# A change to a kernel

A Trainium2 kernel in raw Bass. Each change is traced through the code before it is run; then its result is given, and at the end why.

## The inputs

From the reference program:

~~~python
D_MODEL = 1024
BATCH = 1
SEQ = 256
DEPTH = 2
DEC_BATCH = 8
DEC_SEQ = 4
PAST_LEN = 1024
PAGE_SIZE = 128
N_AB = (DEPTH + 1) // 2
N_C = DEPTH // 2
MLA_HEADS = 8
Q_LORA = 384
KV_LORA = 256
NOPE_DIM = 64
ROPE_DIM = 32
QK_DIM = NOPE_DIM + ROPE_DIM
V_DIM = 64
ROPE_THETA = 10000.0
Q_BLOCK = 128
GLA_HEADS = 4
GLA_DK = 128
GLA_DV = 128
GLA_GATE_RANK = 16
GLA_TAU = 16.0
GLA_CHUNK = 64
S5_GROUP = 16
S5_GROUPS = D_MODEL // S5_GROUP
S5_STATE = 64
DT_MIN = 0.001
DT_MAX = 0.1
D_FF = 4 * D_MODEL
PLE_DIM = 256
EPS = 1e-6
IN_SPLITS = (Q_LORA, KV_LORA, ROPE_DIM, GLA_HEADS * GLA_DK, GLA_HEADS * GLA_DK,
             GLA_HEADS * GLA_DV, GLA_GATE_RANK, GLA_HEADS * GLA_DV)
IN_AB = sum(IN_SPLITS)
MIX_AB = MLA_HEADS * V_DIM + GLA_HEADS * GLA_DV
kernel_name = 'mla_gla_s5_hybrid_step'
~~~

The reference program's inputs, by name, type and shape:

~~~text
x_prompt: float32 [1, 256, 1024]
x_sample: float32 [8, 4, 1024]
cache_ckv: float32 [1, 80, 128, 256]
cache_kpe: float32 [1, 80, 128, 32]
state_gla: float32 [1, 8, 4, 128, 128]
state_s5_re: float32 [1, 8, 64, 64]
state_s5_im: float32 [1, 8, 64, 64]
page_table: int32 [8, 8]
p_prompt: float32 [2, 1, 256, 256]
p_sample: float32 [2, 8, 4, 256]
g_norm_ab: float32 [1, 1024]
w_in_ab: float32 [1, 1024, 2736]
g_qlat: float32 [1, 384]
w_uq: float32 [1, 384, 768]
g_kvlat: float32 [1, 256]
w_ukv: float32 [1, 256, 1024]
g_qh: float32 [1, 96]
g_kh: float32 [1, 96]
w_gla_a2: float32 [1, 16, 512]
b_gla_a: float32 [1, 512]
g_gla_o: float32 [1, 128]
w_out_ab: float32 [1, 1024, 1024]
g_norm_c: float32 [1, 1024]
s5_a_re: float32 [1, 64, 64]
s5_a_im: float32 [1, 64, 64]
s5_log_dt: float32 [1, 64]
s5_b_re: float32 [1, 64, 64, 16]
s5_b_im: float32 [1, 64, 64, 16]
s5_c_re: float32 [1, 64, 16, 64]
s5_c_im: float32 [1, 64, 16, 64]
s5_d: float32 [1, 1024]
w_glu: float32 [1, 1024, 2048]
g_norm_mlp: float32 [2, 1024]
w_up: float32 [2, 1024, 4096]
w_down: float32 [2, 4096, 1024]
g_norm_ple: float32 [2, 1024]
w_ple_gate: float32 [2, 1024, 1024]
w_ple_proj: float32 [2, 256, 1024]
~~~

## The kernel

This version passes the check below. Parts that the changes do not touch are left out, as marked.

~~~python
from contextlib import ExitStack
import numpy as np
import concourse.bass as bass
from concourse import mybir
F32 = mybir.dt.float32
I32 = mybir.dt.int32
ALU = mybir.AluOpType
ACT = mybir.ActivationFunctionType
AX = mybir.AxisListType
P = 128
D, DB = 1024, 8
TP, NS, TS = 256, 8, 4
# ... lines 13 to 16 left out
QB, KB = 3, 2
# ... lines 18 to 24 left out
SB = 32
J = TP // TS + NS
JP = TP // TS
# ... lines 28 to 32 left out
UNITS = (["cq01", "cq2kv0", "kv1x"] + ["gq0", "gq1", "gk0", "gk1", "gv0", "gv1", "gr0", "gr1"]
# ... lines 34 to 37 left out
U = {n: i for i, n in enumerate(UNITS)}
def lay(sizes):
    at, out = 0, {}
# ... lines 41 to 44 left out
CONST, NCONST = lay([("ident", 128), ("tri", 128), ("tri4", 32), ("causal", 384), ("newmask", 32),
                     ("perm", 128), ("cosN", T), ("sinN", T), ("cosC", 256), ("sinC", 256), ("page4", 4),
                     ("seqmask", 8)])
PARAM, NPARAM = lay([("g_ab", 8), ("g_mlp0", 8), ("g_ple0", 8), ("g_c", 8), ("g_mlp1", 8), ("g_ple1", 8),
# ... lines 49 to 57 left out
class Groups:
    def __init__(self):
        self.of = {}
        self.order = {"main": 0, "side": 0}
        self.freed = [0] * 8
    def add(self, name, kind, readers=1):
        n = self.order[kind]
        bank = n % 4 + (4 if kind == "side" else 0)
        self.of[name] = (kind, bank, n + 1, self.freed[bank], readers)
        self.order[kind] += 1
        self.freed[bank] += readers
def plan():
    g = Groups()
    side = lambda name, r=1: g.add(name, "side", r)
    main = lambda name, r=1: g.add(name, "main", r)
# ... lines 73 to 85 left out
        for tt in range(3):
# ... lines 87 to 102 left out
    for tt in range(2):
# ... lines 104 to 121 left out
    for tt in range(3):
# ... lines 123 to 146 left out
    main("ol0", 2)
    pairs(26, NP)
    side("mT1")
    side("mB1", 2)
    side("l1")
    main("ol1", 2)
    side("oa")
    for i in range(8):
        main(("out", i))
# ... lines 156 to 165 stand in the diff
        side(("ss", 1 + 3 * L))
        for i in range(FB):
            main(("up", L, i), 2)
        if L == 0:
            for i in range(8):
                side(("G", i), 4)
            for i in range(16):
                side(("BT", i))
        for i in range(8):
            main(("down", L, i))
        side(("ss", 2 + 3 * L))
        for i in range(8):
            main(("proj", L, i))
            main(("gate", L, i), 1)
    return g
def program(nc, ins, outs):
    g = plan()
    ctx = ExitStack()
    with ctx:
        sb = lambda name, n, dt=F32: ctx.enter_context(nc.sbuf_tensor(name, [P, n], dt))
        sem = lambda name: ctx.enter_context(nc.semaphore(name))
        ring = [sb(f"ring{i}", UNIT) for i in range(RING)]
        hT = sb("hT", DB * T)
        nT = sb("nT", DB * T)
        sq = sb("sq", 4 * T)
        rs = sb("rs", T)
        const = sb("const", NCONST)
        par = sb("par", NPARAM)
        ones = sb("ones", 4 * P)
        pT = sb("pT", 2 * T)
        eps = sb("eps", 1)
        table = sb("table", NS * NPG, I32)
        table2 = sb("table2", NS * NPG, I32)
        arena = sb("arena", NARENA)
        tmp = sb("tmp", 600)
        PS = [ctx.enter_context(nc.psum_tensor(f"ps{i}", [P, 512], F32)) for i in range(8)]
        def view(buf, offset, size, **shape):
            v = buf[:, offset:offset + size]
            if shape:
                keys = list(shape)
                v = v.rearrange("p (" + " ".join(keys) + ") -> p " + " ".join(keys), **{k: shape[k] for k in keys})
            return v
        ab = lambda name, **s: view(arena, *AB[name], **s)
        s5 = lambda name, **s: view(arena, *S5A[name], **s)
        cst = lambda name, **s: view(const, *CONST[name], **s)
        prm = lambda name, **s: view(par, *PARAM[name], **s)
        bc = lambda ap, shape: ap.broadcast_to(shape)
        h3 = view(hT, 0, DB * T, b=DB, t=T)
        n3 = view(nT, 0, DB * T, b=DB, t=T)
# ... lines 215 to 230 left out
        S = ab("S", k=NPG, b=NS, c=32)
# ... lines 232 to 253 left out
        at = kto
# ... lines 255 to 283 left out
        mix = n3
        Bre, Bim = s5("Bre", s=SB, i=4, c=32), s5("Bim", s=SB, i=4, c=32)
        Cre, Cim = s5("Cre", s=SB, i=5, c=32), s5("Cim", s=SB, i=5, c=32)
        toep = s5("toep", s=SB, i=4, c=32)
        a2 = s5("a2", f=FB, t=T)
        to0, a20, b0 = S5A["toep"][0], S5A["a2"][0], S5A["Bre"][0]
        braw = [view(arena, to0 + 512 * i, 512, s=SB, c=16) for i in range(2)]
# ... lines 291 to 308 stand in the diff
         unstack_in, out_done) = sems("const_in params_in x_in w_in lin_in p_in0 p_in1 kpe_in table_in wukT_in s5raw_in x0_in "
                                      "stack_in unstack_in out_done")
        main_ready, side_ready, sumsq_step, atto_half, cpage_used = sems("main_ready side_ready sumsq_step atto_half cpage_used")
        dve_step, act_step = sems("dve_step act_step")
        (ones_set, ga_one, qbd_zero, s5_zero, toep_zero, sq_ready, n_ready, cqn_ready, ckvn_ready, kpeg_ready, kpe_squared, kper_ready, qh_ready, kh_ready,
# ... lines 314 to 325 stand in the diff
        page_in = [sem(f"page_in{i}") for i in range(4)]
        table2_in = sem("table2_in")
        cpage_in = [sem(f"cpage_in{i}") for i in range(SLOTS)]
        evacuated = [sem(f"evacuated{i}") for i in range(8)]
        block = ctx.enter_context(nc.Block())
        def result(eng, name):
            kind, bank, n = g.of[name][:3]
            eng.wait_ge(main_ready if kind == "main" else side_ready, n)
            return PS[bank]
        def bank_of(name):
            return evacuated[g.of[name][1]]
        def copied(eng, name, n=None):
            _, bank, _, before, readers = g.of[name]
            eng.wait_ge(evacuated[bank], before + (readers if n is None else n))
        def unit_done(u):
            n = UNITS[u]
            last = {"cq01": "cq1", "cq2kv0": "ckv0", "kv1x": "ga"}.get(n)
            if last is None:
# ... lines 344 to 351 left out
                elif n[:4] == "down":
                    last = ("down", int(n[4]), int(n[6:]) // 2)
                elif n[:4] == "proj":
                    last = ("proj", int(n[4]), 7)
                elif n[:4] == "gate":
                    last = ("gate", int(n[4]), 2 * int(n[6:]) + 1)
# ... lines 358 to 363 stand in the diff
            sp.dma_start(par[:, :], ins["param"]).then_inc(params_in, 16)
            sp.dma_start(hT[:, :], ins["x"]).then_inc(x_in, 16)
            sp.dma_start(table2[0:1, :], ins["table"]).then_inc(table2_in, 16)
            def weights(lo, hi):
                for u in range(lo, hi):
                    if u >= RING:
                        sp.wait_ge(main_ready, unit_done(u - RING))
                    sp.dma_start(ring[u % RING][:, :], ins["stream"][u]).then_inc(unit_in[u % RING], 16)
            def page(n):
                return sp.value_load(table2[0:1, n:n + 1], min_val=0, max_val=POOL - 1)
            def page_pairs(lo, hi):
                for p in range(lo, hi):
                    if p >= 4:
                        sp.wait_ge(side_ready, g.of[("sc", p - 4)][2])
                    for j in range(2):
                        sp.dma_start(pages[:, p % 4, j].rearrange("p k n -> p (k n)"),
                                     ins["ckvT"][bass.ds(page(2 * p + j), 1)].rearrange("o p n -> (o p) n")).then_inc(page_in[p % 4], 16)
            def value_pages(lo, hi):
                for n in range(lo, hi):
                    m = n - SLOTS
                    if m >= 0:
                        sp.wait_ge(cpage_used, m + 1 if m < 31 else m)
                    if m >= 31:
                        sp.wait_ge(main_ready, g.of["ol0"][2])
                    sp.dma_start(cpages[:, n % SLOTS], ins["ckv"][bass.ds(page(n), 1)].rearrange("o p n -> (o p) n")).then_inc(cpage_in[n % SLOTS], 16)
            first = U["up0_0"] + 1
            weights(0, first)
            sp.wait_ge(table2_in, 16)
            sp.wait_ge(main_ready, g.of["kpss"][2])
            page_pairs(0, 22)
            sp.wait_ge(gmix_ready, GH)
            copied(sp, ("su", GH - 1, 1))
            value_pages(0, SLOTS)
            page_pairs(22, 30)
# ... lines 398 to 404 stand in the diff
                pool.memset(ones[:, i * P:(i + 1) * P], v).then_inc(ones_set, 1)
            pool.memset(eps[:, :], EPS).then_inc(ones_set, 1)
            pool.memset(ga[0:32, :], 1.0).then_inc(ga_one, 1)
            pool.memset(ab("qbd"), 0.0).then_inc(qbd_zero, 1)
            pool.memset(ab("qpe"), 0.0).then_inc(qbd_zero, 1)
            pool.dma_start(table[0:1, :], ins["table"]).then_inc(table_in, 16)
# ... lines 411 to 413 left out
            for i in range(NG):
                for j in range(4):
                    pg = page(i // 2, 4 * (i % 2) + j)
                    pool.dma_start(kpe[32 * j:32 * j + 32, i, :], ins["kpeT"][bass.ds(pg, 1)].rearrange("o p k -> (o p) k")).then_inc(kpe_in, 16)
            pool.dma_start(arena[:, 0:AB["cqn"][0]], ins["wu"]).then_inc(w_in, 16)
            pool.dma_start(arena[:, So + 1024:So + 2048], ins["wukT"]).then_inc(wukT_in, 16)
            pool.dma_start(lin[0:17, :], ins["lin"]).then_inc(lin_in, 16)
            pool.dma_start(pT[:, :], ins["p"][0]).then_inc(p_in0, 16)
            pool.wait_ge(ckvn_ready, 1)
            pool.dma_start(outs["ckv"], ab("ckvn")).then_inc(out_done, 16)
            copied(pool, "kpe")
            pool.dma_start(outs["kpe"], kpen[64:96, :]).then_inc(out_done, 16)
            pool.wait_ge(main_ready, g.of[("att", H - 1)][2])
            for h in range(GH + 1):
                if h >= 2:
                    copied(pool, ("su", h - 2, 0))
                    copied(pool, ("su", h - 2, 1))
                    pool.dma_start(outs["gla_s"][h - 2], s0[h % 2].rearrange("p b v -> p (b v)")).then_inc(s0_out[h % 2], 16)
                if h < GH:
                    if h >= 2:
                        pool.wait_ge(s0_out[h % 2], 16 * (h // 2))
                    pool.dma_start(s0[h % 2].rearrange("p b v -> p (b v)"), ins["s0"][h]).then_inc(s0_in[h % 2], 16)
            for h in range(GH):
                copied(pool, ("gs", h, 1))
            for h in range(GH):
                pool.dma_start(outs["gla_p"][h], st[:, h, 3]).then_inc(out_done, 16)
            copied(pool, ("su", GH - 1, 0))
            copied(pool, ("su", GH - 1, 1))
            pool.dma_start(outs["gla_s"][GH - 1], s0[(GH - 1) % 2].rearrange("p b v -> p (b v)")).then_inc(s0_out[(GH - 1) % 2], 16)
            copied(pool, "oa")
            pool.wait_ge(out_done, 16 * (2 + GH))
            for i in range(2):
                pool.wait_ge(s0_out[i], 16 * GH // 2)
            for i, n in enumerate(("b_re", "b_im")):
                pool.dma_start(arena[:, to0 + 512 * i:to0 + 512 * i + 512], ins[n]).then_inc(s5raw_in, 16)
            for i, n in enumerate(("c_re", "c_im")):
                pool.dma_start(arena[:, to0 + 1024 + 512 * i:to0 + 1536 + 512 * i], ins[n]).then_inc(s5raw_in, 16)
# ... lines 451 to 474 stand in the diff
        @block.tensor
        def _(pe):
            def bank(name):
                _, b, _, before, _ = g.of[name]
                if before:
                    pe.wait_ge(evacuated[b], before)
                return PS[b]
            def ready(ins, name):
                ins.then_inc(main_ready if g.of[name][0] == "main" else side_ready, 1)
            def unit(name):
                u = U[name]
                pe.wait_ge(unit_in[u % RING], 16 * (u // RING + 1))
                return ring[u % RING]
            def sumsq(k):
                ps = bank(("ss", k))
                for b in range(DB):
                    pe.wait_ge(sq_ready, 8 * k + b + 1)
# ... lines 492 to 496 left out
            def project(name, w, col, m, width, rhs, wait=None, base=0, off=0, blocks=DB, last=True, first=True):
# ... lines 498 to 506 left out
            def norm_wait(k):
                return lambda b: pe.wait_ge(n_ready, 8 * k + b + 1)
# ... lines 509 to 586 left out
            ident = cst("ident")
# ... lines 588 to 594 left out
            for h in range(H):
                mm = pe.matmul(ps[0:TN, h * TN:h * TN + TN], kh[0:QK, h, TP:T], qh[0:QK, h, TP:T], start=h == 0, stop=h == H - 1,
                               skip_group_check=True)
# ... lines 598 to 625 left out
            for q in range(4):
                for k in range(KB):
                    at = (q * KB + k) * 64
# ... lines 629 to 696 left out
            for h in range(GH):
# ... lines 698 to 709 left out
                for c in range(1, NCH):
                    mm = pe.matmul(ps[:, GC * c:GC * c + GC], st[:, h, c - 1], qb[:, h, GC * c:GC * c + GC], start=False, stop=c == NCH - 1,
                                   skip_group_check=True)
# ... lines 713 to 731 left out
            def weighted_values(c):
# ... lines 733 to 741 left out
                for n in range(32 * c, 32 * c + 32):
                    pe.wait_ge(cpage_in[n % SLOTS], 16 * (n // SLOTS + 1))
                    b, kk = n // NPG, n % NPG
                    for k in range(KB):
                        at = P * k + 32 * (b - 4 * c)
# ... lines 747 to 793 left out
            def s5_matrices():
                pe.wait_ge(b_copied, 16)
                pe.wait_ge(c_copied, 20)
                for i in range(8):
                    ps = bank(("G", i))
                    for s in range(4):
                        for n, (bm, cm) in enumerate(((Bre, Cre), (Bim, Cim))):
                            blk = 4 * i + s
# ... lines 802 to 810 left out
            def ple(L):
# ... lines 812 to 814 left out
                for i in range(8):
                    project(("proj", L, i), wp, P * i, P, D, lambda k: p3[:, k], blocks=2)
                    if i % 2 == 0:
                        w = unit(f"gate{L}_{i // 2}")
                    project(("gate", L, i), w, P * (i % 2), P, 256, nk, norm_wait(2 + 3 * L) if i == 0 else None)
            mlp(0)
            ple(0)
            sumsq(3)
# ... lines 823 to 829 stand in the diff
                        blk = 2 * i + s
# ... lines 831 to 849 stand in the diff
                project(("glu_a", i), w, 0, P, 256, nk)
                project(("glu_g", i), w, P, P, 256, nk)
            mlp(1)
            ple(1)
        @block.scalar
        def _(act):
            step = [0]
            def link(ins):
                step[0] += 1
                ins.then_inc(act_step, 1)
                act.wait_ge(act_step, step[0])
            def squares(k):
                for b in range(DB):
# ... lines 863 to 870 left out
                    act.activation(sq3[:, b % 4], h3[:, b], ACT.Square).then_inc(sq_ready, 1)
# ... lines 872 to 885 left out
            act.activation(kpen[64:96, :], ps[64:96, 0:T], ACT.Copy).then_inc(bank_of("kpe"), 1)
            ps = result(act, "ga")
            act.wait_ge(ga_one, 1)
            act.activation(ga[0:16, :], ps[0:16, 0:T], ACT.Copy).then_inc(bank_of("ga"), 1)
            copied(act, "kpe")
            act.activation(sq96k[64:96], bc(kpen[64:96, :].unsqueeze(1), [32, H, T]), ACT.Square).then_inc(kpe_squared, 1)
            rsqrt(tA, "cqss", scale=1.0 / (QB * P))
            rsqrt(tB, "ckvss", scale=1.0 / (KB * P))
            for i in range(GH):
                ps = result(act, ("gq", i))
                act.activation(gq[:, i], ps[:, 0:T], ACT.Copy, scale=float(GD) ** -0.5).then_inc(bank_of(("gq", i)), 1)
# ... lines 897 to 912 left out
            for tt in range(2):
                ps = result(act, ("v", tt))
                act.activation(vtok[:, tt], ps[:, :], ACT.Copy).then_inc(bank_of(("v", tt)), 1)
            ps = result(act, "ctok")
            act.activation(ab("ctok")[0:TN, :], ps[0:TN, 0:256], ACT.Copy).then_inc(bank_of("ctok"), 1)
# ... lines 918 to 928 left out
            for h in range(H):
# ... lines 930 to 936 left out
                if h >= 2:
                    if h % 2 == 0:
                        act.wait_ge(atto_half, h // 2)
                    else:
                        act.wait_ge(main_ready, g.of[("atto", (h - 2) // 2)][2])
                act.activation(pTt[:, h % 2], ps[:, 0:384], ACT.Copy).then_inc(bank_of(("attT", h)), 1)
# ... lines 943 to 959 left out
            for h in range(GH):
                ps = result(act, ("ktok", h))
                act.activation(ktok[:, h, 0:TP], ps[:, 0:TP], ACT.Copy).then_inc(bank_of(("ktok", h)), 1)
                act.activation(ktok[0:TN, h, TP:384], ps[0:TN, TP:384], ACT.Copy).then_inc(bank_of(("ktok", h)), 1)
# ... lines 964 to 977 left out
            def weights(c):
                copied(act, f"mB{c}")
                act.activation(S[:, :, 4 * c:4 * c + 4], S[:, :, 4 * c:4 * c + 4], ACT.Exp, scale=SCALE).then_inc(p_all, 1)
                new = ab("snew")[0:TN, P * c:P * c + P]
                act.activation(new, new, ACT.Exp, scale=SCALE).then_inc(p_all, 1)
# ... lines 983 to 1003 left out
            act.wait_ge(out_done, 16 * (2 + GH))
            act.activation(cf(0), prm("log_dt"), ACT.Exp).then_inc(s5_exp, 1)
# ... lines 1006 to 1008 left out
            act.activation(cf(4), cf(1), ACT.Exp).then_inc(s5_sin, 1)
            act.activation(cf(5), cf(2), ACT.Sin).then_inc(s5_sin, 1)
            act.activation(cf(6), cf(2), ACT.Sin, scale=0.5).then_inc(s5_sin, 1)
            table_with_exp_and_ln()
            act.wait_ge(s5_zero, 1)
            for e in range(4):
# ... lines 1015 to 1018 left out
                for r, dst in enumerate((Bre, Bim)):
                    for half in range(2):
                        lo = 64 * half
                        act.activation(dst[lo:lo + 64, :, 3 - e, 16 * half:16 * half + 16], src[r][lo:lo + 64], ACT.Copy).then_inc(b_copied, 1)
# ... lines 1023 to 1035 left out
            for i in range(8):
                ps = result(act, ("G", i))
                copied(act, ("G", i), 2)
                for k in (2, 3):
                    act.activation(toep[32 * k:32 * k + 32, 4 * i:4 * i + 4, k:4], ps[0:32, :].rearrange("p (s i c) -> p s i c", s=4, i=4)[:, :, 0:4 - k],
                                   ACT.Copy).then_inc(bank_of(("G", i)), 1)
            for i in range(0, 16, 2):
                ps = result(act, ("BT", i))
                act.activation(Bre[:, 2 * i:2 * i + 4].rearrange("p s i c -> p (s i c)"), ps[:, :], ACT.Copy).then_inc(bank_of(("BT", i)), 1)
            squares(2)
            rsqrt(rs[:, :], ("ss", 2))
# ... lines 1047 to 1060 stand in the diff
            rsqrt(rs[:, :], ("ss", 4))
            for i in range(FB):
                relu(1, i)
            squares(5)
            rsqrt(rs[:, :], ("ss", 5))
            gates(16, [("gate", 1, i) for i in range(8)])
        @block.vector
        def _(dve):
            step = [0]
            V = nc.vector
            def link(ins):
                step[0] += 1
                ins.then_inc(dve_step, 1)
                dve.wait_ge(dve_step, step[0])
            def norm(k, gain):
                copied(dve, ("ss", k))
                for b in range(DB):
# ... lines 1078 to 1081 left out
                    V.scalar_tensor_tensor(o, x, gain[:, b:b + 1], r, ALU.mult, ALU.mult).then_inc(n_ready, 1)
# ... lines 1083 to 1085 left out
            for i in range(3):
                ps = result(dve, f"cq{i}")
                copied(dve, f"cq{i}", 1)
                V.tensor_scalar(cqn[:, i], ps[:, 0:T], prm("g_qlat")[:, i:i + 1], None, ALU.mult).then_inc(bank_of(f"cq{i}"), 1)
            for i in range(2):
                ps = result(dve, f"ckv{i}")
                copied(dve, f"ckv{i}", 1)
                V.tensor_scalar(ckvn[:, i], ps[:, 0:T], prm("g_kvlat")[:, i:i + 1], None, ALU.mult).then_inc(bank_of(f"ckv{i}"), 1)
            for name, n, x, done in (("cqss", QB, cqn, cqn_ready), ("ckvss", KB, ckvn, ckvn_ready)):
                copied(dve, name)
                V.tensor_tensor(x, x, bc((tA if n == QB else tB).unsqueeze(1), [P, n, T]), ALU.mult).then_inc(done, 1)
# ... lines 1097 to 1107 left out
            V.tensor_scalar(ab("kpe"), ab("kpe"), prm("g_kpe"), None, ALU.mult).then_inc(ckpe_scaled, 1)
            dve.wait_ge(ckpe_scaled, 1)
            kpc = ab("kpe", c=4, b=2, n=256)
            for c in range(4):
# ... lines 1112 to 1114 left out
                V.tensor_tensor(krt[:, c % 2], ps[:, :].rearrange("p (b n) -> p b n", b=2), bc(cst("sinC").unsqueeze(1), [P, 2, 256]), ALU.mult).then_inc(bank_of(("krotc", c)), 1)
                link(V.tensor_tensor(kpc[:, c], kpc[:, c], bc(cst("cosC").unsqueeze(1), [P, 2, 256]), ALU.mult))
                copied(dve, ("krotc", c))
                V.tensor_tensor(kpc[:, c], kpc[:, c], krt[:, c % 2], ALU.add).then_inc(ckpe_ready, 1)
# ... lines 1119 to 1124 left out
            for h in range(H):
                ps = result(dve, ("q", h))
                copied(dve, ("q", h), 1)
                V.tensor_scalar(qh[0:QK, h], ps[0:QK, 0:T], prm("g_qh")[0:QK], None, ALU.mult).then_inc(bank_of(("q", h)), 1)
            copied(dve, "kpe")
            V.tensor_scalar(kh[64:96, 0], kpen[64:96, :], prm("g_kh")[64:96], None, ALU.mult).then_inc(kpeg_ready, 1)
            for h in range(H):
                ps = result(dve, ("k", h))
                copied(dve, ("k", h), 1)
                V.tensor_scalar(kh[0:NOPE, h], ps[0:NOPE, 0:T], prm("g_kh")[0:NOPE], None, ALU.mult).then_inc(bank_of(("k", h)), 1)
# ... lines 1135 to 1154 left out
            V.tensor_tensor(kh[64:96], r96[64:96], bc(tB[64:96].unsqueeze(1), [32, H, T]), ALU.mult).then_inc(kh_ready, 1)
# ... lines 1156 to 1168 left out
            for h in range(H):
                V.tensor_tensor(snew[0:TN, :, h], ps[0:TN, TN * h:TN * h + TN].rearrange("p (b t) -> p b t", t=TS), nm, ALU.add).then_inc(bank_of("snew"), 1)
            def key_sums(lo, hi):
                for p in range(lo, hi):
                    b, k = p // 4, 2 * (p % 4)
                    for j in range(2):
                        copied(dve, ("ke", p, j))
                        V.tensor_reduce(ssq[:, (k + j) * NS + b], ksq[:, j], AX.X, ALU.add).then_inc(ksum_ready, 1)
# ... lines 1177 to 1231 left out
            for h in range(GH):
                for c in range(NCH):
                    name = ("gs", h, c % 2)
                    ps = result(dve, name)
                    add = ps[:, P * (c // 2):P * (c // 2) + P]
# ... lines 1237 to 1242 left out
            for h in range(GH):
# ... lines 1244 to 1249 left out
                V.tensor_scalar(ogt[:, h], ps[:, 0:T], prm("g_o"), None, ALU.mult).then_inc(bank_of(("go", h)), 1)
# ... lines 1251 to 1256 left out
                for c in range(2):
                    ps = result(dve, ("su", h, c))
                    V.tensor_tensor(s0[h % 2][:, 4 * c:4 * c + 4], s0[h % 2][:, 4 * c:4 * c + 4], ps[:, :].rearrange("p (b v) -> p b v", v=GD),
                                    ALU.add).then_inc(bank_of(("su", h, c)), 1)
            def four(x, c):
                return x[:, :, 4 * c:4 * c + 4]
            def key_squares(c):
# ... lines 1264 to 1266 left out
                ss = ssq.rearrange("p (k b) h -> p k b h", b=NS)
                kp = kpss.rearrange("p (k b) -> p k b", b=NS)
                V.tensor_tensor(four(ss, c), four(ss, c), bc(four(kp, c).unsqueeze(3), [P, NPG, 4, H]), ALU.add).then_inc(ssq_ready, 1)
# ... lines 1270 to 1279 left out
            def maxima(c):
                ps = result(dve, f"mT{c}")
                V.tensor_reduce(stat[:, c:c + 1], ps[:, 0:P], AX.X, ALU.max).then_inc(bank_of(f"mT{c}"), 1)
                copied(dve, f"mT{c}")
                V.tensor_scalar(diag[:, P * c:P * c + P], cst("ident"), stat[:, c:c + 1], None, ALU.mult).then_inc(diag_ready, 1)
            def less_maxima(c):
                ps = result(dve, f"mB{c}")
                Sc = four(S, c).rearrange("p k b c -> p k (b c)")
                V.tensor_tensor(Sc, Sc, bc(ps[:, 0:P].unsqueeze(1), [P, NPG, P]), ALU.subtract).then_inc(bank_of(f"mB{c}"), 1)
                new = ab("snew")[0:TN, P * c:P * c + P]
                V.tensor_tensor(new, new, ps[0:TN, 0:P], ALU.subtract).then_inc(bank_of(f"mB{c}"), 1)
# ... lines 1291 to 1317 left out
            def add_to_h(names):
                for i, n in enumerate(names):
                    ps = result(dve, n)
                    V.tensor_tensor(h3[:, i], h3[:, i], ps[:, 0:T], ALU.add).then_inc(bank_of(n), 1)
# ... lines 1322 to 1326 left out
            def gated(base, values, gates, permuted=False):
                for i in range(8):
# ... lines 1329 to 1338 left out
                    V.tensor_tensor(h, h, x, ALU.add).then_inc(h_gated, 1)
            add_to_h([("out", i) for i in range(8)])
            norm(1, prm("g_mlp0"))
            def s5_prepare():
# ... lines 1343 to 1347 left out
                t0, t1 = tA[:, 0:32], tA[:, 32:64]
# ... lines 1349 to 1356 left out
                V.tensor_scalar(cf(2), cf(2), 3.1415925, -3.1415925, ALU.min, ALU.max).then_inc(s5_angle, 1)
                up(0, range(0, 2))
                dve.wait_ge(s5_sin, 3)
                tt(cf(6), cf(6), cf(6), ALU.mult)
                link(V.tensor_scalar(cf(6), cf(6), -2.0, 1.0, ALU.mult, ALU.add))
                lr, li, l2r, l2i, l4r, l4i = (cf(i) for i in range(7, 13))
                tt(lr, cf(4), cf(6), ALU.mult)
                tt(li, cf(4), cf(5), ALU.mult)
                for (pr, pi), (xr, xi) in (((l2r, l2i), (lr, li)), ((l4r, l4i), (l2r, l2i))):
                    tt(t0, xr, xr, ALU.mult)
                    tt(t1, xi, xi, ALU.mult)
                    tt(pr, t0, t1, ALU.subtract)
                    tt(t0, xr, xi, ALU.mult)
                    tt(pi, t0, t0, ALU.add)
                for i, (x, s) in enumerate(((l4r, 1.0), (l4i, -1.0), (l4i, 1.0), (l4r, 1.0))):
                    link(V.tensor_scalar(cf(16 + i), x, s, None, ALU.mult))
                tt(t0, are, are, ALU.mult)
                tt(t1, aim, aim, ALU.mult)
                tt(cf(13), t0, t1, ALU.add)
                link(V.reciprocal(cf(13), cf(13)))
                link(V.tensor_scalar(cf(14), lr, -1.0, None, ALU.add))
                tt(t0, cf(14), are, ALU.mult)
                tt(t1, li, aim, ALU.mult)
                tt(cf(15), t0, t1, ALU.add)
                tt(cf(15), cf(15), cf(13), ALU.mult)
                tt(t0, li, are, ALU.mult)
                tt(t1, cf(14), aim, ALU.mult)
                tt(t0, t0, t1, ALU.subtract)
                tt(cf(14), t0, cf(13), ALU.mult)
                def cmul(out, x, cr, ci, done):
                    cr, ci = (bc(c.unsqueeze(2), [P, SB, 16]) for c in (cr, ci))
# ... lines 1388 to 1392 left out
                    V.tensor_tensor(out[1], t16[0], t16[1], ALU.add).then_inc(done, 1)
# ... lines 1394 to 1402 left out
                V.tensor_copy(t0[:, 0:1], cf(0)[:, 0:1]).then_inc(c_power, 1)
# ... lines 1404 to 1410 left out
                    up(0, range(10 + 2 * e, 12 + 2 * e))
            s5_prepare()
            up(0, range(20, FB))
            dve.wait_ge(toep_zero, 1)
            for i in range(8):
                ps = result(dve, ("G", i))
# ... lines 1417 to 1422 stand in the diff
            add_to_h([("down", 0, i) for i in range(8)])
# ... lines 1424 to 1454 stand in the diff
            up(1, range(FB))
            add_to_h([("down", 1, i) for i in range(8)])
            norm(5, prm("g_ple1"))
            gated(16, [("proj", 1, i) for i in range(8)], [("gate", 1, i) for i in range(8)])
def constants():
    c = np.zeros((P, NCONST), np.float32)
    def put(name, rows, a):
        at, n = CONST[name]
        c[rows, at:at + n] = a
    p = np.arange(P)
    put("ident", slice(None), np.eye(P))
    put("tri", slice(None), (p[:, None] <= p[None, :]) & (p[:, None] // GC == p[None, :] // GC))
# ... lines 1467 to 1492 left out
def arrays(a):
# ... lines 1494 to 1503 left out
    at = np.cumsum([0, 384, 256, 32, 512, 512, 512, 16, 512])
# ... lines 1505 to 1538 left out
    put("s5_d", np.tile(a["s5_d"][0].reshape(SB, 32).T, (4, 1)))
# ... lines 1540 to 1546 left out
    states = lambda w: w.reshape(SB, P, 16).transpose(1, 0, 2).reshape(P, -1)
    r = {
        "const": constants(), "param": par, "x": blocks(x.T), "stream": np.stack(stream),
        "table": a["page_table"].reshape(1, -1),
        "wu": np.concatenate(wu, 1),
        "p": np.stack([blocks(np.concatenate([a["p_prompt"][i][0], a["p_sample"][i].reshape(TN, -1)], 0).T) for i in range(2)]),
        "kpeT": a["cache_kpe"][0].transpose(0, 2, 1),
        "ckvT": a["cache_ckv"][0].reshape(pool, PAGE, KB, P).transpose(0, 3, 2, 1).reshape(pool, P, KB * PAGE),
        "ckv": a["cache_ckv"][0],
        "lin": np.concatenate([a["w_gla_a2"][0], a["b_gla_a"]], 0),
        "wukT": ukv[:, :, :NOPE].reshape(256, 4, P).transpose(2, 1, 0).reshape(P, -1),
# ... lines 1558 to 1564 stand in the diff
        "s5_p": (P, 64), "s5_s": (P, 512)}
def kernel(**inputs):
    import concourse.bacc as bacc
    from concourse.bass_utils import run_bass_kernel_spmd
    nc = bacc.Bacc("TRN2", target_bir_lowering=False, num_devices=1)
    data = arrays(inputs)
    ins = {k: nc.dram_tensor(f"in_{k}", v.shape, mybir.dt.from_np(v.dtype), kind="ExternalInput").ap() for k, v in data.items()}
    outs = {k: nc.dram_tensor(f"out_{k}", s, F32, kind="ExternalOutput").ap() for k, s in OUTS.items()}
    program(nc, ins, outs)
    got = run_bass_kernel_spmd(nc, [{f"in_{k}": v for k, v in data.items()}], core_ids=[0]).results[0]
    got = {k: np.asarray(got[f"out_{k}"]) for k in OUTS}
    def tokens(m, b):
# ... lines 1577 to 1585 left out
~~~

## The check

Each version is built for the chip and then run in the instruction-level simulator with its race detector on. The run must end, and the outputs must be finite and agree with the reference within bounds. A version can fail by a data race, a semaphore race, a deadlock, NaN or inf, wrong values, a read of memory that it has not written, or a refusal by the build. The simulator fills memory that was never written with NaN and refuses most reads of bytes that still belong to an earlier tile. The race detector takes semaphore waits and drains, with what follows from them, as order. Queue order serves between TensorE's matmuls and transposes, except in the row-tile case below; on another engine it does not order a compute instruction's write after an earlier compute instruction's read, whatever the distance. It also counts as data races, when nothing orders them, two engines on one PSUM bank and 32-partition quadrant, reads included; two matmuls from different row tiles of one tiling mode into one bank and quadrant; and two Pool instructions in which different Q7 cores both read or both write the same 16 partitions, the cores being counted from each operand's start partition. A wait on an engine's compute instruction covers its earlier compute instructions. Most reads of SBUF or PSUM bytes last written under another tensor's name are refused, padding included.

## Change 1, to the kernel above

~~~diff
--- before.py
+++ after.py
@@ -156,10 +156,12 @@
     for L in range(2):
         if L == 1:
             side(("ss", 3))
-            for i in range(16):
-                main(("v5", i))
-            for i in range(8):
-                main(("y5", i))
+            for i in range(-3, 8):
+                for j in range(2):
+                    if i + 3 < 8:
+                        main(("v5", 2 * i + 6 + j), 4)
+                if i >= 0:
+                    main(("y5", i))
             for i in range(8):
                 main(("glu_a", i))
                 main(("glu_g", i))
@@ -291,18 +293,23 @@
         craw = [view(arena, to0 + 1024 + 512 * i, 512, s=SB, c=16) for i in range(2)]
         cur = [view(arena, to0 + 2048 + 512 * i, 512, s=SB, c=16) for i in range(2)]
         t16 = [view(arena, to0 + 3072 + 512 * i, 512, s=SB, c=16) for i in range(2)]
-        vb = view(arena, a20, J * 64, j=J, r=2, s=SB)
-        ustk = view(arena, a20 + J * 64, SB * J, s=SB, j=J)
-        X = view(arena, b0, 2 * SB * J, r=2, s=SB, j=J)
+        ustk = view(arena, a20, SB * J, s=SB, j=J)
+        to = a20 + SB * J
+        rcos, rsin, mag = (view(arena, to + SB * JP * i, SB * JP, s=SB, j=JP) for i in range(3))
+        rt = [view(arena, to + SB * JP * 2 + 1024 * i, 1024) for i in range(2)]
+        vs0 = to + 3 * SB * JP
+        vs = view(arena, vs0, 512, r=2, s=SB, b=NS)
+        fin0 = vs0 + 512
+        fin = view(arena, fin0, 64, r=2, s=SB)
+        X = view(arena, b0, 2 * SB * 128, r=2, s=SB, j=128)
+        x0v = view(pT, 0, 512, r=2, s=SB, b=NS)
+        zq = [view(nT, 512 * i, 512, r=2, s=4, j=JP) for i in range(2)]
+        zs = [view(nT, 1024 + 512 * i, 512, r=2, s=4, j=JP) for i in range(2)]
+        zt = view(tmp, 0, 512, r=2, s=4, j=JP)
+        pq = [view(sq, 512 * i, 512, r=2, s=4, j=JP) for i in range(2)]
+        xt = view(sq, 0, 1024, o=2, r=2, s=SB, b=NS)
         coef = s5("coef")
         cf = lambda i: coef[:, 32 * i:32 * (i + 1)]
-        xs0 = a20 + J * 64 + SB * J
-        fin0 = xs0 + 512 + 1024
-        prod = view(arena, fin0 + 64, 128, o=2, r=2, s=SB)
-        fin = view(arena, fin0, 64, r=2, s=SB)
-        part = view(arena, fin0 + 192, 64, r=2, s=SB)
-        xs = view(arena, a20 + J * 64 + SB * J, 512, r=2, s=SB, b=NS)
-        xt = view(arena, a20 + J * 64 + SB * J + 512, 1024, o=2, r=2, s=SB, b=NS)
         def sems(names):
             return [sem(n) for n in names.split()]
         (const_in, params_in, x_in, w_in, lin_in, p_in0, p_in1, kpe_in, table_in, wukT_in, s5raw_in, x0_in, stack_in,
@@ -314,12 +321,12 @@
          qbd_ready, qpe_ready, negmax_ready, p_exp, p_ready, softplus_ready, lg_ready, diff_ready, decay_ready, gla_ready,
          vmask_ready, gmix_ready, ckpe_squared, ckpe_scaled, ckpe_ready, m_ready, diag_ready, p_all, states_ready, ksum_ready, ssq_ready, kfactor_ready,
          gate_exp, h_gated, s5_exp, s5_sin, s5_lambda, s5_angle, b_power, c_power, b_copied, c_copied, pow_done, x_start, scan_ready,
-         y_ready, gelu_ready, final_ready, cpow_used) = sems(
+         pool_step, rotation_ready, turned_back, toep_d, x_ready) = sems(
             "ones_set ga_one qbd_zero s5_zero toep_zero sq_ready n_ready cqn_ready ckvn_ready kpeg_ready kpe_squared kper_ready qh_ready kh_ready "
             "qbd_ready qpe_ready negmax_ready p_exp p_ready softplus_ready lg_ready diff_ready decay_ready gla_ready "
             "vmask_ready gmix_ready ckpe_squared ckpe_scaled ckpe_ready m_ready diag_ready p_all states_ready ksum_ready ssq_ready kfactor_ready "
             "gate_exp h_gated s5_exp s5_sin s5_lambda s5_angle b_power c_power b_copied c_copied pow_done x_start scan_ready "
-            "y_ready gelu_ready final_ready cpow_used")
+            "pool_step rotation_ready turned_back toep_d x_ready")
         unit_in = [sem(f"unit_in{i}") for i in range(RING)]
         s0_in = [sem(f"s0_in{i}") for i in range(2)]
         s0_out = [sem(f"s0_out{i}") for i in range(2)]
@@ -358,6 +365,16 @@
                 else:
                     last = ("glu_g", int(n[3:]))
             return g.of[last][2]
+        def stack(eng, tokens):
+            for i in tokens:
+                for q in range(4):
+                    eng.dma_start(ustk[32 * i:32 * i + 32].rearrange("p (b q) j -> p b q j", q=4)[:, :, q],
+                                  n3[32 * q:32 * q + 32, :, i * J:(i + 1) * J]).then_inc(stack_in, 16)
+        def unstack(eng, tokens):
+            for i in tokens:
+                for q in range(4):
+                    eng.dma_start(n3[32 * q:32 * q + 32, :, i * J:(i + 1) * J],
+                                  ustk[32 * i:32 * i + 32].rearrange("p (b q) j -> p b q j", q=4)[:, :, q]).then_inc(unstack_in, 16)
         @block.sync
         def _(sp):
             sp.dma_start(const[:, :], ins["const"]).then_inc(const_in, 16)
@@ -398,7 +415,13 @@
             value_pages(SLOTS, 32)
             page_pairs(30, NP)
             value_pages(32, NS * NPG)
-            weights(first, len(UNITS))
+            weights(first, U["glu4"] + 1)
+            sp.wait_ge(n_ready, 32)
+            stack(sp, range(2))
+            for i in range(8):
+                copied(sp, ("y5", i))
+            unstack(sp, range(2))
+            weights(U["glu4"] + 1, len(UNITS))
         @block.gpsimd
         def _(pool):
             for i, v in enumerate((1.0 / 1024, 1.0 / 96, 1.0 / 128, 1.0)):
@@ -451,24 +474,62 @@
             pool.memset(arena[:, b0:to0], 0.0).then_inc(s5_zero, 1)
             pool.wait_ge(c_copied, 20)
             pool.memset(arena[:, to0:to0 + SB * 128], 0.0).then_inc(toep_zero, 1)
+            for i in range(8):
+                pool.wait_ge(main_ready, g.of[("down", 0, i)][2])
+            step = [0]
+            def link(ins):
+                step[0] += 1
+                ins.then_inc(pool_step, 1)
+                pool.wait_ge(pool_step, step[0])
+            tt = lambda o, x, y, op: link(pool.tensor_tensor(o, x, y, op))
+            small = [rt[i][:, 0:32] for i in range(2)]
+            def squared(out, x):
+                tt(small[0], x[0], x[0], ALU.mult)
+                tt(small[1], x[1], x[1], ALU.mult)
+                tt(out[0], small[0], small[1], ALU.subtract)
+                tt(small[0], x[0], x[1], ALU.mult)
+                tt(out[1], small[0], small[0], ALU.add)
+            power = [(cf(0), cf(1)), (cf(2), cf(3))]
+            squared(power[0], (cf(6), cf(5)))
+            squared(power[1], power[0])
+            for _ in range(2):
+                tt(cf(4), cf(4), cf(4), ALU.mult)
+            link(pool.memset(rcos[:, :, 0:1], 1.0))
+            link(pool.memset(rsin[:, :, 0:1], 0.0))
+            n, at = 1, 1
+            while n < JP:
+                pr, pi = (bc(x.unsqueeze(2), [P, SB, n]) for x in power[at])
+                a, b = (rt[i][:, 0:SB * n].rearrange("p (s n) -> p s n", n=n) for i in range(2))
+                for out, cr, ci, op in ((rcos, pr, pi, ALU.subtract), (rsin, pi, pr, ALU.add)):
+                    tt(a, rcos[:, :, 0:n], cr, ALU.mult)
+                    tt(b, rsin[:, :, 0:n], ci, ALU.mult)
+                    tt(out[:, :, n:2 * n], a, b, op)
+                n *= 2
+                if n < JP:
+                    squared(power[1 - at], power[at])
+                at = 1 - at
+            link(pool.tensor_copy(mag, bc(cf(4).unsqueeze(2), [P, SB, JP])))
+            pool.memset(mag[:, :, 0:1], 0.0).then_inc(rotation_ready, 1)
             pool.wait_ge(main_ready, g.of[("proj", 0, 7)][2])
+            pool.dma_start(pT[:, 0:512], ins["x0"]).then_inc(x0_in, 16)
+            for i in range(8):
+                blk = slice(4 * i, 4 * i + 4)
+                pool.wait_ge(scan_ready, i + 1)
+                if i == 0:
+                    pool.wait_ge(sq_ready, 32)
+                    copied(pool, ("ss", 3))
+                z = zs[i % 2]
+                pool.tensor_tensor(pq[0], z, bc(rcos[:, blk].unsqueeze(1), [P, 2, 4, JP]), ALU.mult)
+                pool.memset(X[:, :, blk, 0:1], 0.0)
+                link(pool.tensor_tensor(pq[1], z, bc(rsin[:, blk].unsqueeze(1), [P, 2, 4, JP]), ALU.mult))
+                pool.tensor_tensor(X[:, 0, blk, 1:JP + 1], pq[0][:, 0], pq[1][:, 1], ALU.subtract)
+                link(pool.tensor_tensor(X[:, 1, blk, 1:JP + 1], pq[0][:, 1], pq[1][:, 0], ALU.add))
+                pool.tensor_copy(fin[:, :, blk], X[:, :, blk, JP]).then_inc(turned_back, 1)
+            pool.wait_ge(states_ready, 1)
+            pool.wait_ge(x_ready, 8)
+            pool.dma_start(outs["s5_p"], arena[:, fin0:fin0 + 64]).then_inc(out_done, 16)
+            pool.dma_start(outs["s5_s"], arena[:, vs0:vs0 + 512]).then_inc(out_done, 16)
             pool.dma_start(pT[:, :], ins["p"][1]).then_inc(p_in1, 16)
-            pool.wait_ge(n_ready, 32)
-            for i in range(4):
-                for q in range(4):
-                    pool.dma_start(ustk[32 * i:32 * i + 32].rearrange("p (b q) j -> p b q j", q=4)[:, :, q],
-                                   n3[32 * q:32 * q + 32, :, i * J:(i + 1) * J]).then_inc(stack_in, 16)
-            pool.wait_ge(main_ready, g.of[("v5", 15)][2])
-            for r in range(2):
-                pool.dma_start(X[:, r, :, JP:J], ins["x0"][r].rearrange("p (s b) -> p s b", b=NS)).then_inc(x0_in, 16)
-            pool.wait_ge(gelu_ready, 8)
-            for i in range(4):
-                for q in range(4):
-                    pool.dma_start(n3[32 * q:32 * q + 32, :, i * J:(i + 1) * J],
-                                   ustk[32 * i:32 * i + 32].rearrange("p (b q) j -> p b q j", q=4)[:, :, q]).then_inc(unstack_in, 16)
-            pool.wait_ge(states_ready, 2)
-            pool.dma_start(outs["s5_p"], arena[:, fin0:fin0 + 64]).then_inc(out_done, 16)
-            pool.dma_start(outs["s5_s"], arena[:, xs0:xs0 + 512]).then_inc(out_done, 16)
             pool.wait_ge(h_gated, 24)
             pool.dma_start(outs["y"], hT[:, :]).then_inc(out_done, 16)
             pool.wait_ge(out_done, 16 * (2 + GH + 2 + 1))
@@ -823,7 +884,10 @@
             pe.wait_ge(stack_in, 256)
             for i in range(16):
                 copied(pe, ("BT", i))
-            for i in range(16):
+            for i in range(8):
+                copied(pe, ("G", i))
+            pe.wait_ge(toep_d, 1)
+            def inputs(i):
                 ps = bank(("v5", i))
                 for s in range(2):
                     for r, bm in enumerate((Bre, Bim)):
@@ -831,19 +895,24 @@
                         mm = pe.matmul(ps[:, (2 * s + r) * J:(2 * s + r) * J + J], bm[:, blk].rearrange("p i c -> p (i c)"), ustk[:, blk],
                                        start=s == 0 and r == 0, stop=s == 1 and r == 1, skip_group_check=True)
                 ready(mm, ("v5", i))
-            pe.wait_ge(scan_ready, 1)
-            pe.wait_ge(x0_in, 32)
-            for i in range(8):
-                copied(pe, ("G", i))
-            for i in range(8):
+            def outputs(i):
                 ps = bank(("y5", i))
+                for s in range(4):
+                    pe.matmul(ps[:, s * J:s * J + J], toep[:, 4 * i + s].rearrange("p i c -> p (i c)"), ustk[:, 4 * i + s],
+                              start=s == 0, stop=False, skip_group_check=True)
+                pe.wait_ge(x_ready, i + 1)
                 for s in range(4):
                     blk = 4 * i + s
                     o = ps[:, s * J:s * J + J]
-                    pe.matmul(o, Cre[:, blk, 1:5].rearrange("p i c -> p (i c)"), X[:, 0, blk], start=s == 0, stop=False, skip_group_check=True)
-                    pe.matmul(o, Cim[:, blk, 1:5].rearrange("p i c -> p (i c)"), X[:, 1, blk], start=False, stop=False, skip_group_check=True)
-                    mm = pe.matmul(o, toep[:, blk].rearrange("p i c -> p (i c)"), ustk[:, blk], start=False, stop=s == 3, skip_group_check=True)
+                    pe.matmul(o, Cre[:, blk, 1:5].rearrange("p i c -> p (i c)"), X[:, 0, blk, 0:J], start=False, stop=False, skip_group_check=True)
+                    mm = pe.matmul(o, Cim[:, blk, 1:5].rearrange("p i c -> p (i c)"), X[:, 1, blk, 0:J], start=False, stop=s == 3, skip_group_check=True)
                 ready(mm, ("y5", i))
+            for i in range(-3, 8):
+                if i + 3 < 8:
+                    inputs(2 * i + 6)
+                    inputs(2 * i + 7)
+                if i >= 0:
+                    outputs(i)
             pe.wait_ge(unstack_in, 256)
             for i in range(8):
                 w = unit(f"glu{i}")
@@ -1047,14 +1116,25 @@
             gates(0, [("gate", 0, i) for i in range(8)])
             squares(3)
             rsqrt(rs[:, :], ("ss", 3))
-            act.wait_ge(stack_in, 256)
-            for i in range(0, 16, 2):
+            act.wait_ge(n_ready, 32)
+            stack(act, range(2, 4))
+            act.wait_ge(x0_in, 16)
+            def sample_inputs(i):
                 ps = result(act, ("v5", i))
-                act.activation(vb[:, :, :, 2 * i:2 * i + 2].rearrange("p j r s -> p s r j"), ps[:, 0:4 * J].rearrange("p (s r j) -> p s r j", s=2, r=2),
+                act.activation(vs[:, :, 2 * i:2 * i + 2], ps[:, 0:4 * J].rearrange("p (s r j) -> p r s j", s=2, r=2)[:, :, :, JP:J],
                                ACT.Copy).then_inc(bank_of(("v5", i)), 1)
+            for i in range(-3, 8):
+                if i + 3 < 8:
+                    sample_inputs(2 * i + 6)
+                    sample_inputs(2 * i + 7)
+                if i >= 0:
+                    act.wait_ge(turned_back, i + 1)
+                    act.activation(X[:, :, 4 * i:4 * i + 4, JP:J], x0v[:, :, 4 * i:4 * i + 4], ACT.Copy).then_inc(x_ready, 1)
+                    ps = result(act, ("y5", i))
+                    act.activation(ustk[:, 4 * i:4 * i + 4], ps[:, 0:4 * J].rearrange("p (s j) -> p s j", s=4), ACT.Gelu_apprx_tanh).then_inc(bank_of(("y5", i)), 1)
             for i in range(8):
                 copied(act, ("y5", i))
-                act.activation(ustk[:, 4 * i:4 * i + 4], ustk[:, 4 * i:4 * i + 4], ACT.Gelu_apprx_tanh).then_inc(gelu_ready, 1)
+            unstack(act, range(2, 4))
             table_with_exp_and_ln()
             gates(8, [("glu_g", i) for i in range(8)])
             squares(4)
@@ -1417,6 +1497,12 @@
                 for k in (0, 1):
                     V.tensor_copy(toep[32 * k:32 * k + 32, 4 * i:4 * i + 4, k:4], ps[0:32, :].rearrange("p (s i c) -> p s i c", s=4, i=4)[:, :, 0:4 - k]
                                   ).then_inc(bank_of(("G", i)), 1)
+            for i in range(8):
+                copied(dve, ("G", i))
+            for s in range(SB):
+                t = toep[:, s].rearrange("p i c -> p (i c)")
+                w = V.scalar_tensor_tensor(t, cst("ident"), prm("s5_d")[:, s:s + 1], t, ALU.mult, ALU.add)
+            w.then_inc(toep_d, 1)
             for i in range(1, 16, 2):
                 ps = result(dve, ("BT", i))
                 V.tensor_copy(Bim[:, 2 * i - 2:2 * i + 2].rearrange("p s i c -> p (s i c)"), ps[:, :]).then_inc(bank_of(("BT", i)), 1)
@@ -1424,31 +1510,40 @@
             norm(2, prm("g_ple0"))
             gated(0, [("proj", 0, i) for i in range(8)], [("gate", 0, i) for i in range(8)])
             norm(3, prm("g_c"))
-            for i in range(1, 16, 2):
-                ps = result(dve, ("v5", i))
-                V.tensor_copy(vb[:, :, :, 2 * i:2 * i + 2].rearrange("p j r s -> p s r j"), ps[:, 0:4 * J].rearrange("p (s r j) -> p s r j", s=2, r=2)
-                              ).then_inc(bank_of(("v5", i)), 1)
+            dve.wait_ge(rotation_ready, 1)
+            dve.wait_ge(stack_in, 256)
+            for i in range(8):
+                z = zq[i % 2]
+                for j in range(2):
+                    name = ("v5", 2 * i + j)
+                    ps = result(dve, name)
+                    copied(dve, name, 1)
+                    blk = slice(4 * i + 2 * j, 4 * i + 2 * j + 2)
+                    v = ps[:, 0:4 * J].rearrange("p (s r j) -> p r s j", s=2, r=2)[:, :, :, 0:JP]
+                    two = slice(2 * j, 2 * j + 2)
+                    V.tensor_tensor(z[:, :, two], v, bc(rcos[:, blk].unsqueeze(1), [P, 2, 2, JP]), ALU.mult).then_inc(bank_of(name), 1)
+                    for r in range(2):
+                        V.tensor_tensor(zt[:, r, two], v[:, 1 - r], rsin[:, blk], ALU.mult).then_inc(bank_of(name), 1)
+                for j in range(2):
+                    copied(dve, ("v5", 2 * i + j))
+                V.tensor_tensor(z[:, 0], z[:, 0], zt[:, 0], ALU.add)
+                link(V.tensor_tensor(z[:, 1], z[:, 1], zt[:, 1], ALU.subtract))
+                if i >= 2:
+                    dve.wait_ge(turned_back, i - 1)
+                flat = lambda x: x.rearrange("p s j -> p (s j)")
+                for r in range(2):
+                    w = V.tensor_tensor_scan(flat(zs[i % 2][:, r]), flat(mag[:, 4 * i:4 * i + 4]), flat(z[:, r]), 0.0, ALU.mult, ALU.add)
+                    if r == 0:
+                        link(w)
+                w.then_inc(scan_ready, 1)
+            M = coef[:, 16 * 32:20 * 32].rearrange("p (o r s) -> p o r s", o=2, r=2)
+            dve.wait_ge(turned_back, 8)
             for i in range(12, 16):
-                copied(dve, ("v5", i))
-            M = coef[:, 16 * 32:20 * 32].rearrange("p (o r s) -> p o r s", o=2, r=2)
-            link(V.memset(X[:, :, :, 0:1], 0.0))
-            for j in range(JP):
-                link(V.tensor_tensor(prod, M, bc(X[:, :, :, j].unsqueeze(1), [P, 2, 2, SB]), ALU.mult))
-                link(V.tensor_tensor(part, prod[:, :, 0], prod[:, :, 1], ALU.add))
-                if j < JP - 1:
-                    link(V.tensor_tensor(X[:, :, :, j + 1], part, vb[:, j], ALU.add))
-                else:
-                    V.tensor_tensor(fin, part, vb[:, j], ALU.add).then_inc(states_ready, 1)
-            dve.wait_ge(x0_in, 32)
+                copied(dve, ("v5", i), 1)
             for o in range(2):
-                link(V.tensor_tensor(xt[:, o], X[:, :, :, JP:J], bc(M[:, o].unsqueeze(3), [P, 2, SB, NS]), ALU.mult))
-            link(V.tensor_tensor(xs, xt[:, :, 0], xt[:, :, 1], ALU.add))
-            V.tensor_tensor(xs, xs, vb[:, JP:J].rearrange("p b r s -> p r s b"), ALU.add).then_inc(states_ready, 1)
-            V.tensor_copy(rs[:, 0:1], rs[:, 1:2]).then_inc(scan_ready, 1)
-            for i in range(8):
-                ps = result(dve, ("y5", i))
-                link(V.tensor_tensor(ustk[:, 4 * i:4 * i + 4], ustk[:, 4 * i:4 * i + 4], bc(prm("s5_d")[:, 4 * i:4 * i + 4].unsqueeze(2), [P, 4, J]), ALU.mult))
-                V.tensor_tensor(ustk[:, 4 * i:4 * i + 4], ustk[:, 4 * i:4 * i + 4], ps[:, 0:4 * J].rearrange("p (s j) -> p s j", s=4), ALU.add).then_inc(bank_of(("y5", i)), 1)
+                link(V.tensor_tensor(xt[:, o], x0v, bc(M[:, o].unsqueeze(3), [P, 2, SB, NS]), ALU.mult))
+            link(V.tensor_tensor(vs, vs, xt[:, :, 0], ALU.add))
+            V.tensor_tensor(vs, vs, xt[:, :, 1], ALU.add).then_inc(states_ready, 1)
             gated(8, [("glu_a", i) for i in range(8)], [("glu_g", i) for i in range(8)], permuted=True)
             norm(4, prm("g_mlp1"))
             dve.wait_ge(out_done, 16 * (2 + GH + 2))
@@ -1558,7 +1653,7 @@
         "s0": a["state_gla"][0].transpose(1, 2, 0, 3).reshape(GH, P, NS * GD),
         "b_re": states(a["s5_b_re"][0]), "b_im": states(a["s5_b_im"][0]),
         "c_re": states(a["s5_c_re"][0].transpose(0, 2, 1)), "c_im": states(a["s5_c_im"][0].transpose(0, 2, 1)),
-        "x0": np.stack([a[n][0].reshape(NS, SB, P).transpose(2, 1, 0).reshape(P, -1) for n in ("state_s5_re", "state_s5_im")]),
+        "x0": np.concatenate([a[n][0].reshape(NS, SB, P).transpose(2, 1, 0).reshape(P, -1) for n in ("state_s5_re", "state_s5_im")], 1),
     }
     return {k: np.ascontiguousarray(v) for k, v in r.items()}
 OUTS = {"y": (P, DB * T), "ckv": (P, KB * T), "kpe": (32, T), "gla_p": (GH, P, GD), "gla_s": (GH, P, NS * GD),
~~~

### Trace

1. The diff in order, with sizes T=288, J=72, JP=64, SB=32.
- `plan`: v5 and y5 are interleaved in the main banks; v5 has 4 readers.
- Views: new `ustk`, `rcos`, `rsin`, `mag`, `rt`, `vs`, `fin` in the a2 area; `X` has pitch 128 at `b0`; `x0v` in pT, `zq`/`zs` in nT, `zt` in tmp, `pq`/`xt` in sq.
- Semaphores: five names swapped for `pool_step rotation_ready turned_back toep_d x_ready`.
- Stack and unstack DMAs move from Pool to SP and ACT.
- Pool: builds rotation tables, loads x0, rotates back, writes `fin`.
- PE: `inputs`/`outputs` interleaved, toep first in y5.
- ACT: copies sample columns to `vs`, x0 into `X`, Gelu straight from PSUM.
- DVE: D added into toep, rotation plus scan per four blocks, sample state at the end.
- Host: x0 concatenated to (P,512).

2. Space. `ustk` 32·72=2304; tables 3·2048=6144; `vs` 512; `fin` 64: 9024 words from `a20`. a2 is FB·288; with D_FF/128=32 that is 9216, so `fin` ends inside. sq is 1152 words against 1024; tmp 600 against 512; nT 2304 against 2048; pT 576 against 512. `rt` is two blocks of 1024 over `mag`, and `mag` is written only after the last linked use of `rt`. All fit.

3. Does `X` destroy B still needed? X[r,s] lies at b0+4096r+128s, and Bre[s] at b0+128s. The old X was 4608 words, running 512 beyond Bre in a passing kernel that still needed C afterwards, so the next item is Bim rather than C (the table itself is left out). Thus X block s covers B block s. Pool writes blocks 4i..4i+3 after `scan_ready` i+1, and DVE reached that after `result` of v5 2i and 2i+1, which are exactly the matmuls reading those B blocks. For i=0, v5 0 and 1; for i=7, v5 14 and 15. Later blocks stay intact.

4. Bank schedule. Relative main positions: v0..v5 = 0..5, v6 v7 y0 = 6..8, v8 v9 y1 = 9..11, v14 v15 y4 = 18..20, y5..y7 = 21..23. Position p waits for p−4. y0 needs v4 evacuated and `x_ready` 1; ACT gives that after samples 6 and 7 (already issued by PE) and `turned_back` 1, needing only v0 and v1. v10 at 12 needs y0, which ACT evacuates before asking for v10. y1 at 11 needs v7: DVE trip 3 also waits `turned_back` 2 only after its evacuations. y7 at 23 needs v-free y4..y6 and x_ready 8. The PE, ACT, DVE orders match the plan; no cycle.

5. Evacuation counts. v5: ACT 1, DVE z multiply 1, two zt multiplies, total 4. DVE's `copied(dve, name, 1)` can be met only by ACT, since DVE's own increments follow; it also keeps the two engines off one bank × quadrant. y5: one Gelu read, default 1 reader. These agree.

6. Stack and unstack. Two engines × 2 tokens × 4 q = 16 DMAs = 256 for each semaphore, waited at the full 256. Sources: `n_ready` 32 is norm 3 finished. DVE overwrites nT with `zq` only after `stack_in` 256. Unstack follows all eight Gelu evacuations; these imply turned_back 8, so Pool's `zs` reads and DVE's `zq` reads are over.

Does SP block itself at glu4? `weights(first, U["glu4"] + 1)` waits for the unit RING earlier. RING is left out. With 5 or more slots, that unit is gate0_3 or earlier and is finished before v5; with 4 it would be glu0 and would hang. The cut exactly at glu4 fits 5 slots, but this stays an unseen value. The remaining units come after unstack, and glu0..4 do not need them.

7. Rotation tables. Pool waits all eight `down 0` results, so a2 readers are finished, and DVE's s5_prepare precedes its part of `up`. cf(5), cf(6) are sine and cosine. power[0] doubles the angle to 2θ, power[1] to 4θ. n=1 uses 4θ, n=2 uses 8θ, n=32 uses 128θ and fills 32..63. `squared` never writes a value it still reads, and each step is linked. cf(4) is squared twice: |λ|⁴. cf(16..19), used later as M, are untouched. Whether left-out lines of s5_prepare reuse cf(4..6) is not printed.

8. Arithmetic. z = v·e^(−i4θj): z0 = vr·cos + vi·sin, z1 = vi·cos − vr·sin, matching add and subtract. The scan is mag·state + z; mag at j=0 of every block is zero, so 256-element rows restart at each of four blocks. Turning back gives pq0[0]−pq1[1] and pq0[1]+pq1[0], stored at X[1..64]; X[0]=0. fin takes X[64] before ACT overwrites 64..71 with x0, since ACT waits `turned_back` i+1.

9. Same-engine hazards on DVE. The j=0/1 products are covered by both full `copied` waits. The add is covered by the linked subtract after it. zt is rewritten next trip behind that link. zq[i%2] is read by scans at trip i and rewritten at i+2, with trip i+1's links between. The zs slot waits for `turned_back` i−1, Pool's trip i−2. For i=2 that is 1; for i=7 it is 6. Closed.

10. Pool. `pq[0]` and the memset are covered by the link on `pq[1]`; X[0] by the link on X[1]; this also orders the next trip's pq writes. sq was read by sumsq 3: Pool waits sq_ready 32 and the ss evacuation. All operands are SBUF at partition 0, so no Q7 core crosses and no PSUM is touched, in line with the Trainium skill's PSUM page.

11. x0. The DMA into pT waits proj 0,7. ACT waits x0_in 16. DVE does not wait for it, so is `x0v` read early? `copied(dve, ("v5", i), 1)` for 12..15 needs ACT increments issued after that wait. Closed. The later p[1] DMA waits states_ready 1 and x_ready 8, both readers. The fin DMA needs Pool's own copy done: x_ready 8 implies turned_back 8. vs is complete on the same waits; xt, all r terms, gives the right sum per output o.

12. D in toep. Per block, ident·d[p]+toep places d on the diagonal of the 128×128 stationary operand; s5_d is tiled over the four tokens like ustk. All G evacuations precede it, PE waits `toep_d`, and ACT's G loop needs nothing DVE withholds there. The y5 group has one start at s=0, other columns overwrite on clear bits, then C matmuls accumulate. The Trainium skill's PSUM page states that one first flag per bank with disjoint columns works.

13. Could Gelu overwrite a ustk block still wanted? Blocks 4i..4i+3 are read by v5 2i, 2i+1 and y5 i, all before main_ready of y5 i.

14. sq and tmp against ACT's `gates(8)`. Its buffers are in left-out lines. zt reads end before scan_ready 8, which glu_g follows, so tmp is safe. `xt` in sq is only ordered before gated(8) on DVE; if gates wrote sq it would race, but nothing printed shows that. squares(4) follows h updates that come after `xt` on DVE, behind the linked add and the later operations.

15. Weighing. No printed line gives a fault. Among the unseen points are RING and where gates stores. The riskiest new access is Pool's X write over Bre/Bim while PE still runs v5; `pool.wait_ge(scan_ready, i + 1)` behind DVE's `result` closes it. The forecast is a pass.

Verdict before the run: it passes the check (chance of passing: 77 in 100).

### Result

The version passed the check.

## Why change 1 passed

A near version failed with a data race:

~~~text
RaceCondition: Single-core race (core 0)
WRITE(tmp) without proper synchronization with prior op WRITE(tmp) which is DVE instruction #474, but this WRITE is only synchronized with DVE instructions through #473.
Prior Instruction I-8846 : DVE TensorCopy wait:S[dve_step]>=82 out=[dt.float32@tmp_set:[[600, 128], [1, 1]]] in=[dt.float32@arena_set+31744:[[32736, 128], [1, 1]]]  update:S[s5_lambda]++1
Current Instruction I-8847 : DVE TensorTensor out=[dt.float32@tmp_set:[[600, 128], [1, 32]]] in=[dt.float32@par_set+89:[[185, 128], [1, 32]], dt.float32@par_set+89:[[185, 128], [1, 32]]] op=AluOpType.mult  update:S[dve_step]++1
~~~

From that version to this one (the hunks that bear on the fault; 6 others are left out):

~~~diff
--- before.py
+++ after.py
@@ -477,5 +477,4 @@
             for i in range(8):
                 pool.wait_ge(main_ready, g.of[("down", 0, i)][2])
-            pool.wait_ge(s5_lambda, 1)
             step = [0]
             def link(ins):
@@ -1452,5 +1451,4 @@
                 for i, (x, s) in enumerate(((l4r, 1.0), (l4i, -1.0), (l4i, 1.0), (l4r, 1.0))):
                     link(V.tensor_scalar(cf(16 + i), x, s, None, ALU.mult))
-                V.tensor_copy(t0[:, 0:1], cf(0)[:, 0:1]).then_inc(s5_lambda, 1)
                 tt(t0, are, are, ALU.mult)
                 tt(t1, aim, aim, ALU.mult)
~~~

The easiest place to break is Pool's new table code. It reads `cf(5)` and `cf(6)`, squares `cf(4)` in place and overwrites `cf(0)` to `cf(3)`; the printed lines of DVE's `s5_prepare` use `cf(0)`, `cf(2)`, `cf(4)`, `cf(5)` and `cf(6)`. The passing version has no marker there. It relies on `pool.wait_ge(main_ready, g.of[("down", 0, i)][2])` for all eight. DVE issues its share of `up(0, range(20, FB))` after `s5_prepare()`, and the down products use that result (the body of `up` is left out). By the check's rule, a wait on an engine's compute instruction covers its earlier compute instructions, so the coefficients are settled.

The near version added `pool.wait_ge(s5_lambda, 1)`, signalled by `V.tensor_copy(t0[:, 0:1], cf(0)[:, 0:1]).then_inc(s5_lambda, 1)`. That copy writes `t0` but raises no `dve_step`. The next line, `tt(t0, are, are, ALU.mult)`, rewrites the same column after a wait that reaches only the earlier linked instruction. The message names this pair, I-8846 and I-8847: two DVE writes of `tmp`, synchronized through #473 when #474 is needed. Removing the marker removes the unlinked write, and the down waits make it unnecessary. The deciding rule, that DVE queue order does not order the two writes, comes from the message. The Vector page states staleness for a same-engine read after write, not for this write pair, so its effect on a chip is unclear.

The trace in hindsight. The forecast was right. Step 7 decided the place the near version touched: Pool waits for all eight `down 0` results before using the coefficients. It gave the chain only in brief, as `s5_prepare` preceding DVE's part of `up`, without naming `up(0, range(20, FB))`. Steps 3, 5, 9 and 11 close the other main risks.

Step 1 is false in "five names swapped": the diff removes four names (`y_ready`, `gelu_ready`, `final_ready`, `cpow_used`) and adds five. Nothing later rests on that count.

Step 4 is false in "y7 at 23 needs v-free y4..y6". Position 23 reuses the bank of position 19, which is v15; y4, y5 and y6 are at 20, 21 and 22, in the other three banks.

Steps 6, 7 and 14 rested on left-out lines: RING, other coefficient uses, and where `gates` stores. The pass rules out, in the simulator, the hang feared in step 6 and a race on `sq` from step 14.

To carry over. When a dummy DVE copy is added only to raise another semaphore, check that its scratch destination is not rewritten by a next instruction whose step wait does not count the copy. Check first whether a later wait the consumer already makes covers the same data.
